# A change to a kernel

A Trainium2 kernel in Tile for eight cores. Each change is traced through the code before it is run; then its result is given, and at the end why.

## The inputs

From the reference program:

~~~python
D_MODEL = 1024
BATCH = 1
SEQ = 1024
DEPTH = 1
HEAD_DIM = 64
N_ATTN_HEADS = 8
N_KV_HEADS = 2
GQA_GROUP = N_ATTN_HEADS // N_KV_HEADS
ATTN_WIDTH = N_ATTN_HEADS * HEAD_DIM
KV_WIDTH = N_KV_HEADS * HEAD_DIM
N_RWKV_HEADS = 8
RWKV_WIDTH = N_RWKV_HEADS * HEAD_DIM
MIX_WIDTH = ATTN_WIDTH + RWKV_WIDTH
WINDOW = 128
BLOCK = 128
DECAY_LORA = 64
ICLR_LORA = 64
GATE_LORA = 128
RWKV_SHIFT_WIDTH = 3 * RWKV_WIDTH + DECAY_LORA + ICLR_LORA + GATE_LORA
IN_WIDTH = ATTN_WIDTH + 2 * KV_WIDTH + RWKV_SHIFT_WIDTH
D_FF = 4 * D_MODEL
RMS_EPS = 1e-6
GN_EPS = 64e-5
L2_EPS = 1e-12
NEG_INF = -1e30
kernel_name = 'hybrid_swa_sink_alibi_rwkv7_block'
_drawn_inputs = setup_float32
def setup_float32(seed: int = 0) -> dict:
    key = jax.random.key(0)
    ks = jax.random.split(key, 20)
    f32 = jnp.float32
    L = DEPTH
    def nrm(k, shape, scale):
        return jax.random.normal(k, shape, f32) * scale
    return {
        'x': nrm(ks[0], (BATCH, SEQ, D_MODEL), 1.0),
        'attn_norm_g': 1.0 + nrm(ks[1], (L, D_MODEL), 0.02),
        'w_in': nrm(ks[2], (L, D_MODEL, IN_WIDTH), D_MODEL ** -0.5),
        'attn_sinks': nrm(ks[3], (L, N_ATTN_HEADS), 1.0),
        'rwkv_mu': jax.random.uniform(ks[4], (L, RWKV_SHIFT_WIDTH), f32),
        'w0': jax.random.uniform(ks[5], (L, RWKV_WIDTH), f32, -4.0, 0.0),
        'w2': nrm(ks[6], (L, DECAY_LORA, RWKV_WIDTH), 0.5 * DECAY_LORA ** -0.5),
        'a0': nrm(ks[7], (L, RWKV_WIDTH), 0.1),
        'a2': nrm(ks[8], (L, ICLR_LORA, RWKV_WIDTH), ICLR_LORA ** -0.5),
        'g2': nrm(ks[9], (L, GATE_LORA, RWKV_WIDTH), GATE_LORA ** -0.5),
        'k_k': 0.85 + nrm(ks[10], (L, RWKV_WIDTH), 0.02),
        'k_a': 1.0 + nrm(ks[11], (L, RWKV_WIDTH), 0.02),
        'r_k': nrm(ks[12], (L, RWKV_WIDTH), 0.1),
        'ln_x_w': 1.0 + nrm(ks[13], (L, RWKV_WIDTH), 0.02),
        'ln_x_b': nrm(ks[14], (L, RWKV_WIDTH), 0.02),
        'w_out': nrm(ks[15], (L, MIX_WIDTH, D_MODEL), MIX_WIDTH ** -0.5),
        'mlp_norm_g': 1.0 + nrm(ks[16], (L, D_MODEL), 0.02),
        'w_up': nrm(ks[17], (L, D_MODEL, D_FF), D_MODEL ** -0.5),
        'w_down': nrm(ks[18], (L, D_FF, D_MODEL), D_FF ** -0.5),
        'final_norm_g': 1.0 + nrm(ks[19], (D_MODEL,), 0.02),
    }
def setup_float32(seed=0):
    import zlib
    import numpy as np
    out = dict(_drawn_inputs(seed))
    spreads = {}
    factors = {'attn_norm_g': 3.44,
     'w2': 3.881,
     'a0': 3.799,
     'k_k': 200.0,
     'k_a': 6.749,
     'ln_x_w': 196.383,
     'ln_x_b': 200.0,
     'mlp_norm_g': 15.977,
     'final_norm_g': 23.154,
     'attn_sinks': 64.0}
    for name, (base, spread) in spreads.items():
        noise = np.random.default_rng([zlib.crc32(name.encode()), seed]).standard_normal(out[name].shape)
        drawn = base * np.exp(spread * noise) if base else spread * noise
        out[name] = __import__('jax').numpy.asarray(drawn.astype(out[name].dtype))
    for name, factor in factors.items():
        out[name] = (out[name] * factor).astype(out[name].dtype)
    return out
def setup_inputs():
    return {k: jnp.asarray(v).astype(jnp.bfloat16) for k, v in setup_float32(0).items()}
~~~

## The kernel

This version passes the check below. Parts that the changes do not touch are left out, as marked.

~~~python
import numpy as np
import ml_dtypes
from concourse import mybir
import concourse.bass as bass
from concourse.libnrt import PhysicalAddress
from concourse.replica_groups import get_dma_mask_from_physical, logical_to_physical_core_id
A = mybir.ActivationFunctionType
O = mybir.AluOpType
X = mybir.AxisListType.X
BF = mybir.dt.bfloat16
F32 = mybir.dt.float32
F16 = mybir.dt.float16
U16 = mybir.dt.uint16
I32 = mybir.dt.int32
GROUPS = [list(range(8))]
CE = -float(np.exp(-0.5))
def input_shard_spec():
    return {}
def _consts():
    bf = ml_dtypes.bfloat16
    i = np.arange(128)
    s, t = i[:, None], i[None, :]
    ident = (s == t)
    strict_u = (s < t)
    incl_u = (s <= t)
    strict_l = (t < s)
    m16 = (s // 16 == t // 16)
    up = []
    for w in (32, 64, 128):
        up.append((s // w == t // w) & (s // (w // 2) != t // (w // 2)) & strict_u)
    bones = np.zeros((128, 2))
    bones[:64, 0] = 1
# ... lines 33 to 47 stand in the diff
    qi = np.arange(128)[:, None]
    kj = np.arange(256)[None, :]
    dist = qi - kj + 128
    bias = np.zeros((2, 128, 8, 256), np.float32)
    for e in range(2):
        ok = (dist >= 0) & (dist < 128)
        if e == 0:
            ok = ok & (kj >= 128)
        for h in range(8):
            bias[e, :, h, :] = np.where(ok, -(2.0 ** -(h + 1)) * dist, -1e30)
    flag = np.zeros((8, 128, 10), np.float32)
# ... lines 59 to 74 stand in the diff
    bias_d = nc.inline_tensor(bias_np, name="bias_d")
    from contextlib import ExitStack
    es = ExitStack()
    with es:
        wp = es.enter_context(tc.sbuf_pool(name="wp", bufs=1))
        cp = es.enter_context(tc.sbuf_pool(name="cp", bufs=1))
        pp = es.enter_context(tc.sbuf_pool(name="pp", bufs=1))
        early_cm = tc.sbuf_pool(name="early", bufs=1)
        sp = early_cm.__enter__()
# ... lines 84 to 86 left out
        def bank(shape, dtype=F32):
            return ps.tile(shape, dtype, name="bk", tag="bk", bufs=4)
        def fbank(shape, dtype=F32):
            return ps.tile(shape, dtype, name="fl", tag="fl", bufs=4)
        def tt(o, a, b, op=O.mult, eng=None):
            (eng or V).tensor_tensor(o, a, b, op=op)
        pid_sp = SY.partition_id()
        x = ins["x"][0]
        xo = cp.tile([128, 1024], BF, name="xo")
        xh = cp.tile([128, 1024], BF, name="xh")
        pos = (pid_sp + 7) // 8
        flag = cp.tile([128, 10], F32, name="flag")
        SY.dma_start(out=xo[:], in_=x[bass.ds(pid_sp * 128, 128), :])
        SY.dma_start(out=xh[:], in_=x[bass.ds(((pid_sp + 7) % 8) * 128, 128), :])
        ident = cp.tile([128, 128], BF, name="ident")
        S.dma_start(out=ident[:], in_=id_d[:, :])
        ident = ident[:]
        prm = cp.tile([64, 128], BF, name="prm")
        rows = lambda ap: ap.rearrange("o (r c) -> (o r) c", c=128)
        S.dma_start(out=prm[0:8, :], in_=rows(ins["attn_norm_g"][:, :]))
        S.dma_start(out=prm[16:30, :], in_=rows(ins["rwkv_mu"][:, :]))
        S.dma_start(out=prm[30:34, :], in_=rows(ins["k_k"][:, :]))
        epst = cp.tile([128, 2], F32, name="epst")
        V.memset(epst[:, 0:1], 1e-6)
        V.memset(epst[:, 1:2], 64e-5)
        wl = cp.tile([128, 2, 512], BF, name="wl")
# ... lines 113 to 130 stand in the diff
        G.memset(T2a[:], 0.0)
        G.memset(T2r[:], 0.0)
        cb = cp.tile([128, cb_np.shape[1]], BF, name="cb")
# ... lines 134 to 144 stand in the diff
        wi = ins["w_in"][0].rearrange("(k p) c -> p k c", p=128)
        def load_win(c0, c1):
            SY.dma_start(out=wbig[:, :, c0:c1], in_=wi[:, :, c0:c1])
        load_win(2304, 2560)
        SY.dma_start(out=flag[:], in_=flag_d[bass.ds(pid_sp, 1), :, :].rearrange("o p f -> (o p) f"))
        for j in (2, 3):
            load_win(768 + 256 * j, 1024 + 256 * j)
        SY.dma_start(out=cb[:], in_=cb_d[:, :])
# ... lines 153 to 156 left out
        bias = cp.tile([128, 2048], BF, name="bias")
        SY.dma_start(out=bias[:], in_=bias_d[bass.ds(pos, 1), :, :].rearrange("o p f -> (o p) f"))
        g2 = cp.tile([128, 512], BF, name="g2")
        SY.dma_start(out=g2[:], in_=ins["g2"][0])
        sink = cp.tile([128, 8], BF, name="sink")
        SY.dma_start(out=sink[:], in_=ins["attn_sinks"][0:1, :].partition_broadcast(128))
        lnw = cp.tile([128, 512], BF, name="lnw")
        SY.dma_start(out=lnw[:], in_=ins["ln_x_w"][0:1, :].partition_broadcast(128))
        lnb = cp.tile([128, 512], BF, name="lnb")
        SY.dma_start(out=lnb[:], in_=ins["ln_x_b"][0:1, :].partition_broadcast(128))
        fng = cp.tile([128, 1024], BF, name="fng")
        SY.dma_start(out=fng[:], in_=ins["final_norm_g"].rearrange("(o d) -> o d", o=1).partition_broadcast(128))
        wo = wp.tile([128, 8, 1024], BF, name="wo")
        wov = ins["w_out"][0]
        for j in range(2):
            SY.dma_start(out=wo[:, 4 * j:4 * j + 4, :], in_=wov[512 * j:512 * j + 512, :].rearrange("(k p) f -> p k f", p=128))
        wu = wp.tile([128, 8, 4096], BF, name="wu")
        wuv = ins["w_up"][0].rearrange("(k p) f -> p k f", p=128)
        def load_wu(j):
            return SY.dma_start(out=wu[:, :, 512 * j:512 * j + 512], in_=wuv[:, :, 512 * j:512 * j + 512])
        for j in range(4):
            load_wu(j)
        dum = cp.tile([128, 4], F32, name="dum")
        S.activation(dum[:, 0:1], epst[:, 0:1], A.Sqrt)
        ss1 = cp.tile([128, 4], F32, name="ss1")
        sst = cp.tile([128, 2], F32, name="sst")
        r1 = cp.tile([128, 2], F32, name="r1")
        jk = wpool.tile([128, 1024], BF, name="jk")
        jk2 = wpool.tile([128, 1024], BF, name="jk2")
        for j, xs in enumerate((xo, xh)):
            S.activation(jk[:, 512 * j:512 * j + 512], xs[:, 0:512], A.Square, accum_out=ss1[:, 2 * j:2 * j + 1])
            V.scalar_tensor_tensor(jk2[:, 512 * j:512 * j + 512], xs[:, 512:1024], 1.0, xs[:, 512:1024], op0=O.mult, op1=O.mult, accum_out=ss1[:, 2 * j + 1:2 * j + 2])
# ... lines 189 to 201 stand in the diff
            for hf in range(2):
                V.tensor_scalar(xn[:, 512 * hf:512 * hf + 512], src[:, 512 * hf:512 * hf + 512], rcol, None, op0=O.mult)
                b = bank([128, 4, 128], BF)
                for k in range(4):
                    PE.transpose(b[:, k, :], xn[:, 512 * hf + 128 * k:512 * hf + 128 * k + 128], ident)
                if hf == 0:
                    tt(hT[:, 0:4, c0:c0 + 128], b[:], pT[:, 0:4].unsqueeze(2).to_broadcast([128, 4, 128]))
                else:
                    for k in range(4):
# ... lines 211 to 220 stand in the diff
        V.tensor_scalar(kc0[:], pT[:, 34:38], -0.5, 1.0, op0=O.mult, op1=O.add)
        def proj_shift(c0, M, dst, mucol, bank=bank):
            b = bank([128, 129])
            for k in range(8):
                PE.matmul(b[0:M, :], wbig[:, k, c0:c0 + M], hT[:, k, 127:256], start=(k == 0), stop=(k == 7))
            u = wpool.tile([128, 128], F32, name="ush", tag="ush", bufs=4)
            S.activation(u[0:M, :], b[0:M, 1:129], A.Copy, scale=omm[0:M, mucol:mucol + 1])
            V.scalar_tensor_tensor(dst, b[0:M, 0:128], pT[0:M, 16 + mucol:17 + mucol], u[0:M, :], op0=O.mult, op1=O.add)
        xl = sp.tile([128, 128], BF, name="xl")
        xg = sp.tile([128, 128], BF, name="xg")
        proj_shift(2304, 128, xl[:], 12)
        proj_shift(2432, 128, xg[:], 13)
        S.activation(xl[0:64, :], xl[0:64, :], A.Tanh)
        zk = wpool.tile([128, 4, 128], BF, name="zk")
        zr = sp.tile([128, 4, 128], BF, name="zr")
        zv = sp.tile([128, 4, 128], BF, name="zv")
        for p in range(4):
# ... lines 238 to 244 stand in the diff
        V.tensor_scalar(sg[:], th[:], 0.5, 0.5, op0=O.mult, op1=O.add)
        kr = wpool.tile([128, 4, 128], BF, name="kr")
        sq = wpool.tile([128, 4, 128], BF, name="sq")
        for p in range(4):
# ... lines 249 to 273 stand in the diff
        En = wpool.tile([128, 4, 129], BF, name="En")
        Ef = sp.tile([128, 4], F32, name="Ef")
        Em = sp.tile([128, 4], F32, name="Em")
        for hf in range(2):
            b = bank([128, 2, 129])
            for q in range(2):
                p = 2 * hf + q
                PE.matmul(b[:, q, :], sg[:, 128 * p:128 * p + 128], tri, start=True, stop=True)
            S.activation(E[:, 2 * hf:2 * hf + 2, :], b[:], A.Exp, scale=CE)
            S.activation(En[:, 2 * hf:2 * hf + 2, :], b[:], A.Exp, scale=-CE)
# ... lines 284 to 291 stand in the diff
        kk = wpool.tile([128, 4, 128], BF, name="kk")
        bb = wpool.tile([128, 4, 128], BF, name="bb")
        tt(kk[:], kr[:], bs2[:])
        tt(bb[:], kk[:], avn[:])
        tt(RA[:, :, 0, :], kk[:], E[:, :, 0:128])
        tt(bt[:], bb[:], En[:, :, 1:129])
        def gram(lt, rhs, bank=bank):
            bks = [bank([128, 4, 128]) for _ in range(2)]
            for p in range(4):
                for hp in range(2):
                    R = slice(64 * hp, 64 * hp + 64)
                    PE.matmul(bks[hp][:, p, :], lt(R, p), rhs(R, p), start=True, stop=True)
            return bks
        def ra0(R, p):
            return RA[R, p, 0, :]
        def ra1(R, p):
            return RA[R, p, 1, :]
# ... lines 309 to 323 stand in the diff
            proj_shift(768 + 1024 + 128 * p, 128, zv[:, p, :], 8 + p, fbank)
        kfac = wpool.tile([128, 4, 128], BF, name="kfac")
        for p in range(4):
            G.tensor_scalar(kfac[:, p, :], tha[:, p, :], kc1[:, p:p + 1], kc0[:, p:p + 1], op0=O.mult, op1=O.add)
        kv_ = sp.tile([128, 4, 128], BF, name="kv_")
        tt(kv_[:], zk[:], kfac[:], eng=G)
        tt(kt[:], kv_[:], En[:, :, 1:129], eng=G)
        tt(RA[:, :, 1, :], zr[:], E[:, :, 1:129])
        dEm = sp.tile([128, 4, 128], BF, name="dEm")
        dEf = sp.tile([128, 4, 128], BF, name="dEf")
        tt(dEm[:], bc(ident, 4), Em[:].unsqueeze(2).to_broadcast([128, 4, 128]), eng=G)
        tt(dEf[:], bc(ident, 4), Ef[:].unsqueeze(2).to_broadcast([128, 4, 128]), eng=G)
        kT = sp.tile([128, 256], BF, name="kT")
        b = fbank([128, 256])
# ... lines 338 to 343 stand in the diff
            for k in range(8):
                PE.matmul(b[:, bl, :], hT[:, k, 128 * bl:128 * bl + 128], wbig[:, k, 640:768], start=(k == 0), stop=(k == 7))
        S.activation(va[:], b[:], A.Copy)
        qT = sp.tile([128, 4, 128], BF, name="qT")
# ... lines 348 to 355 stand in the diff
        V.tensor_scalar(sgx[:], sgx[:], 0.5, 0.5, op0=O.mult, op1=O.add)
        win_cm.__exit__(None, None, None)
        mid_cm = tc.sbuf_pool(name="midp", bufs=1, reuse_waits="tile")
        mp = mid_cm.__enter__()
        def mat(name):
            if name[:2] in ("OT", "WU", "XX", "T1"):
                return mp.tile([128, 8, 128], BF, name=name)
            return mp.tile([128, 8, 128], BF, name=name, tag="m", bufs=7)
        Q0 = mat("Q0")
        tt(Q0[:], D[:], bc(ident, 8), op=O.add, eng=G)
        OT = []
        for i in range(3):
            t = mat("OT%d" % i)
            tt(t[:], T1a[:], bc(mO[i], 8), eng=G)
            OT.append(t)
        def gram_evict(dst, bks, mcol):
            m = bc(cu[:, mcol:mcol + 128], 4)
            for hp in range(2):
                V.copy_predicated(dst[:, H[hp], :], m, bks[hp][:])
        def to_tok(src, nm, rhs):
            d = sp.tile([128, 512], BF, name=nm)
            b = fbank([128, 512])
            for p in range(4):
                PE.matmul(b[:, 128 * p:128 * p + 128], src[:, p, :], rhs(p), start=True, stop=True)
            S.activation(d[:], b[:], A.Copy)
            return d
        flip = [0]
        def mm(name, lts, rhs, add=None):
# ... lines 384 to 415 left out
        for hp in range(2):
            S.activation(XX[:, H[hp], 0:64], b[:].rearrange("t (p h j) -> t h p j", p=4, h=2)[:, hp], A.Copy)
        vt = to_tok(zv, "vt", lambda p: cent)
# ... lines 419 to 424 left out
        for o in range(8):
            hp, p = o // 4, o % 4
# ... lines 427 to 435 left out
        tt(dgf[:], idp.unsqueeze(1).to_broadcast([128, 4, 64]), EfEm[:].unsqueeze(2).to_broadcast([128, 4, 64]), eng=G)
        bht = to_tok(bt, "bht", lambda p: dEf[:, p, :])
        kht = to_tok(kt, "kht", lambda p: dEf[:, p, :])
# ... lines 439 to 442 left out
        WU = mm("WU", PT3, Z3, plus(X1))
        pay = mp.tile([128, 2, 4, 64], BF, name="pay")
        b = bank([128, 2, 4, 64])
        for o in range(8):
            hp, p = o // 4, o % 4
            R = slice(64 * hp, 64 * hp + 64)
            c = slice(128 * p + 64 * hp, 128 * p + 64 * hp + 64)
            PE.matmul(b[R, 1, p, :], kht[:, c], vt[:, c], start=True, stop=False)
            PE.matmul(b[R, 1, p, :], bht[:, c], WU[:, o, 64:128], start=False, stop=True)
            PE.matmul(b[R, 0, p, :], WU[:, o, 0:64], bht[:, c], start=True, stop=True)
        tt(pay[:, 0, :, :], b[:, 0, :, :], dgf[:], op=O.add)
        S.activation(pay[:, 1, :, :], b[:, 1, :, :], A.Copy)
        rcv = mp.tile([128, 8, 512], BF, name="rcv")
        with tc.collective(replica_groups=GROUPS, shared_outs=[rcv[:]], sems=1) as cc:
            (sem,) = cc.sems
            cc.remote_dma_broadcast_einops(rcv[:], pay[:].rearrange("p a b c -> p (a b c)"), remote_sem=sem, repeat="R p f -> S p R f")
            trig = cc.last_trigger
            cc.wait_inc(sem, 16, acquire=[rcv[:]])
        for j in range(4, 8):
# ... lines 462 to 473 stand in the diff
        sinkf = mp.tile([128, 8], F32, name="sinkf")
        es_ = mp.tile([128, 8], F32, name="es_")
        rin = mp.tile([128, 8], F32, name="rin")
        pTt = mp.tile([128, 8, 2, 128], BF, name="pTt")
        V.tensor_copy(sinkf[:], sink[:])
        for q in range(4):
            Q = slice(2 * q, 2 * q + 2)
            b = fbank([128, 2, 256])
# ... lines 482 to 489 stand in the diff
            V.tensor_scalar(nm[:, Q], mx[:], -1.0, None, op0=O.mult)
            for hh in range(2):
                h = 2 * q + hh
                S.activation(pe_[:, h, :], b[:, hh, :], A.Exp, bias=nm[:, h:h + 1], accum_out=dsum[:, h:h + 1])
        tt(es_[:], sinkf[:], nm[:], op=O.add)
        S.activation(es_[:], es_[:], A.Exp)
        tt(dsum[:], dsum[:], es_[:], op=O.add)
        V.reciprocal(rin[:], dsum[:])
        S.activation(dum[:, 2:3], rin[:, 0:1], A.Sqrt)
        for q in range(2):
            b = fbank([128, 4, 2, 128], BF)
            for hh in range(4):
                h = 4 * q + hh
                for bl in range(2):
                    PE.transpose(b[:, hh, bl, :], pe_[:, h, 128 * bl:128 * bl + 128], ident)
            V.tensor_copy(pTt[:, 4 * q:4 * q + 4, :, :], b[:])
        mixT = pp.tile([128, 8, 128], BF, name="mixT")
        b = fbank([128, 8, 64])
        for h in range(8):
            kvh = h // 4
            for bl in range(2):
                PE.matmul(b[:, h, :], pTt[:, h, bl, :], va[:, bl, 64 * kvh:64 * kvh + 64], start=(bl == 0), stop=(bl == 1))
        ob = mp.tile([128, 8, 64], BF, name="ob")
        tt(ob[:], b[:], rin[:].unsqueeze(2).to_broadcast([128, 8, 64]))
        b = fbank([128, 4, 128], BF)
# ... lines 515 to 520 stand in the diff
        tt(gl[:], bg[:], lnw[:])
        rk = mp.tile([128, 4, 128], BF, name="rk")
        tt(rk[:], zr[:], kv_[:], eng=G)
        rkb = mp.tile([128, 4, 2], BF, name="rkb")
        tt(rkb[:], bones.unsqueeze(1).to_broadcast([128, 4, 2]), pT[:, 38:42].unsqueeze(2).to_broadcast([128, 4, 2]))
        bb2 = fbank([128, 8])
        for p in range(4):
            PE.matmul(bb2[:, 2 * p:2 * p + 2], rk[:, p, :], rkb[:, p, :], start=True, stop=True)
        bon = mp.tile([128, 8], F32, name="bon")
        V.tensor_copy(bon[:], bb2[:])
        bv = fbank([128, 512], BF)
        for p in range(4):
            PE.transpose(bv[:, 128 * p:128 * p + 128], zv[:, p, :], ident)
        c0 = mp.tile([128, 8, 64], F32, name="c0")
        tt(c0[:], bv[:].rearrange("p (h i) -> p h i", h=8), bon[:].unsqueeze(2).to_broadcast([128, 8, 64]))
# ... lines 536 to 613 stand in the diff
        wdv = ins["w_down"][0].rearrange("(k p) f -> p k f", p=128)
        wd = [[sp.tile([128, 4, 512], BF, name="wd%d_%d" % (j, hf)) for j in range(8)] for hf in range(2)]
        for hf in range(2):
            for j in range(8):
                SY.dma_start(out=wd[hf][j][:], in_=wdv[:, 4 * j:4 * j + 4, 512 * hf:512 * hf + 512])
        h2 = sp.tile([128, 8, 128], BF, name="h2")
        x1T = sp.tile([128, 8, 128], BF, name="x1T")
        for hf in range(2):
            for i in range(4):
                d = 4 * hf + i
                for k in range(4, 8):
                    PE.matmul(xbk[hf][:, i, :], wo[:, k, 128 * d:128 * d + 128], mixT[:, k, :], start=False, stop=(k == 7), skip_group_check=True)
            if hf == 0:
                tt(h2[:, 0:4, :], xbk[0][:], pT[:, 8:12].unsqueeze(2).to_broadcast([128, 4, 128]))
            else:
                tt(h2[:, 4:6, :], xbk[1][:, 0:2, :], pT[:, 12:14].unsqueeze(2).to_broadcast([128, 2, 128]))
                for i in range(2, 4):
                    S.activation(h2[:, 4 + i, :], xbk[1][:, i, :], A.Copy, scale=pT[:, 12 + i:13 + i])
        for hf in range(2):
            S.activation(x1T[:, H[hf], :], xbk[hf][:], A.Copy)
# ... lines 634 to 638 left out
        for f in range(8):
# ... lines 640 to 647 left out
            if f == 1:
# ... lines 649 to 652 left out
                S.activation(jk[:], x1[:], A.Square, accum_out=ss2[:])
                V.tensor_scalar(r2[:], ss2[:], 1.0 / 1024, 1e-6, op0=O.mult, op1=O.add)
                V.reciprocal(r2[:], r2[:])
# ... lines 656 to 660 left out
        fo = sp.tile([128, 1024], BF, name="fo")
        pieces = [(0, 512), (512, 256), (768, 256)]
        for n, (c0_, w) in enumerate(pieces):
            c = slice(c0_, c0_ + w)
            b = bank([128, 512])
            for f in range(32):
                PE.matmul(b[:, 0:w], aT[:, f, :], wd[c0_ // 512][f // 4][:, f % 4, c0_ % 512:c0_ % 512 + w], start=(f == 0), stop=(f == 31))
            V.scalar_tensor_tensor(x2[:, c], b[:, 0:w], r2[:], x1[:, c], op0=O.mult, op1=O.add)
            S.activation(jk[:, c], x2[:, c], A.Square, accum_out=ss3[:, n:n + 1])
            tt(xg2[:, c], x2[:, c], fng[:, c])
            if n == 0:
                V.tensor_scalar(b3[:], ss3[:, 0:1], 1.0 / 1024, 1e-6, op0=O.mult, op1=O.add)
            elif n == 1:
                V.scalar_tensor_tensor(b3[:], ss3[:, 1:2], 1.0 / 1024, b3[:], op0=O.mult, op1=O.add)
        S.activation(r3[:], ss3[:, 2:3], A.Sqrt, scale=1.0 / 1024, bias=b3[:])
        V.reciprocal(r3[:], r3[:])
        S.activation(fo[:, 0:256], xg2[:, 0:256], A.Copy, scale=r3[:])
# ... lines 678 to 706 stand in the diff
~~~

## The check

Each version is built for the chip and then run in the instruction-level simulator with its race detector on. The run must end, and the outputs must be finite and agree with the reference within bounds. A version can fail by a data race, a semaphore race, a deadlock, NaN or inf, wrong values, a read of memory that it has not written, or a refusal by the build. The simulator fills memory that was never written with NaN and refuses most reads of bytes that still belong to an earlier tile. Tile gives a tile its slot at its first write; tiles of one tag take their slots in the order in which the code first writes them, while other ready work may be reordered; a deadlock over slots is found when the kernel is built.

## Change 1, to the kernel above

~~~diff
--- before.py
+++ after.py
@@ -33,15 +33,12 @@
     bones[64:, 1] = 1
     cent = ident.astype(np.float64) - (s // 64 == t // 64) / 64.0
     idp = (s % 64 == np.arange(64)[None, :])
-    sel = np.zeros((128, 4, 128))
     b8 = np.zeros((128, 4, 8))
     for p in range(4):
         for hp in range(2):
-            sel[2 * p + hp, p, 64 * hp:64 * hp + 64] = 1
             b8[64 * hp:64 * hp + 64, p, 2 * p + hp] = 1
     cb = np.concatenate([m16 & strict_l, m16 & strict_u] + up + [idp, bones, cent], axis=1).astype(np.float32).astype(bf)
     ca = np.concatenate([b8.reshape(128, 32).astype(np.float32).astype(bf).view(np.uint16)], axis=1)
-    sl = sel.reshape(128, 512)[0:8].astype(np.float32).astype(bf)
     cu = np.concatenate([strict_u, incl_u], axis=1).astype(np.uint16)
     c = np.arange(129)[None, :]
     tri = ((s < c).astype(np.float32) - (s < 64).astype(np.float32)).astype(np.float16)
@@ -59,16 +56,15 @@
     for c in range(8):
         flag[c, :, c] = 1
         flag[c, :, 8] = c > 0
-    cb = np.concatenate([cb.view(np.uint16), cu, incl_u.astype(np.float32).astype(bf).view(np.uint16)], axis=1).view(bf)
+    cb = np.concatenate([cb.view(np.uint16), cu, incl_u.astype(np.float32).astype(bf).view(np.uint16), (s == (t + 64) % 128).astype(np.float32).astype(bf).view(np.uint16)], axis=1).view(bf)
     ca = np.concatenate([ca, tri.view(np.uint16), np.zeros((128, 1), np.uint16)], axis=1).view(bf)
-    return cb, ca, sl, ident.astype(np.float32).astype(bf), flag, bias.astype(bf).reshape(2, 128, 2048)
+    return cb, ca, ident.astype(np.float32).astype(bf), flag, bias.astype(bf).reshape(2, 128, 2048)
 def kernel(tc, ins, outs):
     nc = tc.nc
     V, S, G, PE, SY = nc.vector, nc.scalar, nc.gpsimd, nc.tensor, nc.sync
     out = outs[0][0]
-    cb_np, ca_np, sl_np, id_np, flag_np, bias_np = _consts()
+    cb_np, ca_np, id_np, flag_np, bias_np = _consts()
     ca_d = nc.inline_tensor(ca_np, name="ca_d")
-    sl_d = nc.inline_tensor(sl_np, name="sl_d")
     cb_d = nc.inline_tensor(cb_np, name="cb_d")
     id_d = nc.inline_tensor(id_np, name="id_d")
     flag_d = nc.inline_tensor(flag_np, name="flag_d")
@@ -113,18 +109,16 @@
         V.memset(wl[:], 0.0)
         one = cp.tile([1, 128], BF, name="one")
         V.memset(one[:], 1.0)
-        w0r = cp.tile([1, 2, 512], BF, name="w0r")
+        w0r = cp.tile([1, 512], BF, name="w0r")
         G.dma_start(out=prm[34:38, :], in_=rows(ins["k_a"][:, :]))
         G.dma_start(out=prm[8:16, :], in_=rows(ins["mlp_norm_g"][:, :]))
         G.dma_start(out=prm[38:42, :], in_=rows(ins["r_k"][:, :]))
+        G.dma_start(out=prm[42:46, :], in_=rows(ins["a0"][:, :]))
         G.dma_start(out=wl[0:64, 0, :], in_=ins["w2"][0])
         G.dma_start(out=wl[64:128, 1, :], in_=ins["a2"][0])
-        G.dma_start(out=w0r[:, 0, :], in_=ins["w0"][:, :])
-        G.dma_start(out=w0r[:, 1, :], in_=ins["a0"][:, :])
+        G.dma_start(out=w0r[:], in_=ins["w0"][:, :])
         ca = cp.tile([128, ca_np.shape[1]], BF, name="ca")
         G.dma_start(out=ca[:], in_=ca_d[:, :])
-        selt = cp.tile([8, 512], BF, name="selt")
-        G.dma_start(out=selt[:], in_=sl_d[:, :])
         T1r = sp.tile([128, 8, 128], BF, name="T1r")
         T2a = sp.tile([128, 8, 128], BF, name="T2a")
         T2r = sp.tile([128, 8, 128], BF, name="T2r")
@@ -134,11 +128,11 @@
         m16l = cb[:, 0:128]
         m16u = cb[:, 128:256]
         mO = [cb[:, 256 + 128 * i:384 + 128 * i] for i in range(3)]
+        swp = cb[:, 1218:1346]
         idp = cb[:, 640:704]
         bones = cb[:, 704:706]
         cent = cb[:, 706:834]
         cu = cb[:, 834:1090].bitcast(U16)
-        sel = selt[:].rearrange("p (a b) -> p a b", a=4)
         b8 = ca[:, 0:32].rearrange("p (a b) -> p a b", a=4)
         tri = ca[:, 32:161].bitcast(F16)
         wbig = wpool.tile([128, 8, 2560], BF, name="win")
@@ -189,13 +183,12 @@
             tt(sst[:, j:j + 1], ss1[:, 2 * j:2 * j + 1], ss1[:, 2 * j + 1:2 * j + 2], op=O.add)
             S.activation(r1[:, j:j + 1], sst[:, j:j + 1], A.Sqrt, scale=1.0 / 1024, bias=epst[:, 0:1])
             V.reciprocal(r1[:, j:j + 1], r1[:, j:j + 1])
-        S.activation(dum[:, 1:2], r1[:, 1:2], A.Tanh)
         rh = cp.tile([128, 1], F32, name="rh")
         tt(rh[:], r1[:, 1:2], flag[:, 8:9])
         pb = bank([128, 64], BF)
-        PE.transpose(pb[:, 0:42], prm[0:42, :], ident[0:42, 0:42])
-        pT = cp.tile([128, 42], F32, name="pT")
-        V.tensor_copy(pT[:], pb[:, 0:42])
+        PE.transpose(pb[:, 0:46], prm[0:46, :], ident[0:46, 0:46])
+        pT = cp.tile([128, 46], F32, name="pT")
+        V.tensor_copy(pT[:], pb[:, 0:46])
         hT = wpool.tile([128, 8, 256], BF, name="hT")
         def norm_T(src, rcol, c0, nm):
             xn = wpool.tile([128, 1024], BF, name=nm)
@@ -211,10 +204,13 @@
                         S.activation(hT[:, 4 + k, c0:c0 + 128], b[:, k, :], A.Copy, scale=pT[:, 4 + k:5 + k])
         norm_T(xo, r1[:, 0:1], 128, "xno")
         norm_T(xh, rh[:], 0, "xnh")
+        S.activation(dum[:, 1:2], hT[:, 7, 0:1], A.Tanh)
         omm = cp.tile([128, 16], F32, name="omm")
         V.tensor_scalar(omm[:, 0:14], pT[:, 16:30], -1.0, 1.0, op0=O.mult, op1=O.add)
         kng = cp.tile([128, 4], F32, name="kng")
         V.tensor_scalar(kng[:], pT[:, 30:34], -1.0, None, op0=O.mult)
+        a0h = cp.tile([128, 4], F32, name="a0h")
+        V.tensor_scalar(a0h[:], pT[:, 42:46], 0.5, None, op0=O.mult)
         kc1 = cp.tile([128, 4], F32, name="kc1")
         V.tensor_scalar(kc1[:], pT[:, 34:38], 0.5, None, op0=O.mult)
         kc0 = cp.tile([128, 4], F32, name="kc0")
@@ -238,7 +234,7 @@
             proj_shift(768 + 512 + 128 * p, 128, zk[:, p, :], 4 + p)
         bw = bank([128, 512])
         PE.matmul(bw[:], xl[:], wl[:, 0, :], start=True, stop=False)
-        PE.matmul(bw[:], one[:], w0r[:, 0, :], start=False, stop=True)
+        PE.matmul(bw[:], one[:], w0r[:], start=False, stop=True)
         th = wpool.tile([128, 512], F32, name="th")
         S.activation(th[:], bw[:], A.Tanh, scale=0.5)
         sg = wpool.tile([128, 512], F16, name="sg")
@@ -249,25 +245,25 @@
             V.tensor_scalar(kr[:, p, :], zk[:, p, :], kng[:, p:p + 1], None, op0=O.mult)
         for q in range(2):
             tt(sq[:, 2 * q:2 * q + 2, :], kr[:, 2 * q:2 * q + 2, :], kr[:, 2 * q:2 * q + 2, :])
-        bs = bank([8, 128])
-        for p in range(4):
-            PE.matmul(bs[:], b8[:, p, :], sq[:, p, :], start=(p == 0), stop=(p == 3))
-        nv = sp.tile([8, 128], F32, name="nv")
+        bs = bank([128, 8])
+        for p in range(4):
+            PE.matmul(bs[:], sq[:, p, :], b8[:, p, :], start=(p == 0), stop=(p == 3))
+        nv = sp.tile([128, 8], F32, name="nv")
         V.tensor_scalar(nv[:], bs[:], 1e-24, None, op0=O.max)
-        nr = sp.tile([8, 128], F32, name="nr")
-        nt = sp.tile([8, 128], F32, name="nt")
+        nr = sp.tile([128, 8], F32, name="nr")
+        nt = sp.tile([128, 8], F32, name="nt")
         V.tensor_scalar(nr[:].bitcast(I32), nv[:].bitcast(I32), -0.5, 1597463007.0, op0=O.mult, op1=O.add)
-        nrb = sp.tile([8, 128], BF, name="nrb")
+        nrb = sp.tile([128, 8], BF, name="nrb")
         for it in range(2):
             tt(nt[:], nr[:], nr[:])
             V.scalar_tensor_tensor(nt[:], nt[:], -0.5, nv[:], op0=O.mult, op1=O.mult)
             V.scalar_tensor_tensor((nr if it == 0 else nrb)[:], nt[:], 1.5, nr[:], op0=O.add, op1=O.mult)
         ba = bank([128, 4, 128])
         for p in range(4):
-            PE.matmul(ba[:, p, :], wl[:, 1, 128 * p:128 * p + 128], xl[:], start=True, stop=False)
-            PE.matmul(ba[:, p, :], w0r[:, 1, 128 * p:128 * p + 128], one[:], start=False, stop=True)
+            PE.matmul(ba[:, p, :], wl[:, 1, 128 * p:128 * p + 128], xl[:], start=True, stop=True)
         tha = wpool.tile([128, 4, 128], BF, name="tha")
-        S.activation(tha[:], ba[:], A.Tanh, scale=0.5)
+        for p in range(4):
+            S.activation(tha[:, p, :], ba[:, p, :], A.Tanh, scale=0.5, bias=a0h[:, p:p + 1])
         avn = wpool.tile([128, 4, 128], BF, name="avn")
         V.tensor_scalar(avn[:], tha[:], -0.5, -0.5, op0=O.mult, op1=O.add)
         E = wpool.tile([128, 4, 129], BF, name="E")
@@ -284,8 +280,10 @@
             S.activation(Ef[:, 2 * hf:2 * hf + 2], b[:, :, 128], A.Exp, scale=CE)
             S.activation(Em[:, 2 * hf:2 * hf + 2], b[:, :, 0], A.Exp, scale=-CE)
         bs2 = bank([128, 4, 128])
-        for p in range(4):
-            PE.matmul(bs2[:, p, :], sel[:, p, :], nrb[:], start=True, stop=True)
+        nrx = sp.tile([128, 8, 64], BF, name="nrx")
+        V.tensor_copy(nrx[:], nrb[:].unsqueeze(2).to_broadcast([128, 8, 64]))
+        for p in range(4):
+            PE.matmul(bs2[:, p, :], nrx[:, 2 * p:2 * p + 2, :].rearrange("q a b -> q (a b)"), ident, start=True, stop=True)
         RA = sp.tile([128, 4, 2, 128], BF, name="RA")
         bt = sp.tile([128, 4, 128], BF, name="bt")
         kt = sp.tile([128, 4, 128], BF, name="kt")
@@ -309,15 +307,15 @@
         def bc(m, n):
             return m.unsqueeze(1).to_broadcast([128, n, 128])
         H = [slice(0, 4), slice(4, 8)]
+        bU = gram(lambda R, p: bt[R, p, :], ra0)
         bL = gram(ra0, lambda R, p: bt[R, p, :])
-        bU = gram(lambda R, p: bt[R, p, :], ra0)
         D = sp.tile([128, 8, 128], BF, name="D")
         DT = sp.tile([128, 8, 128], BF, name="DT")
         T1a = sp.tile([128, 8, 128], BF, name="T1a")
         for hp in range(2):
+            S.activation(T1a[:, H[hp], :], bU[hp][:], A.Copy)
             tt(D[:, H[hp], :], bL[hp][:], bc(m16l, 4))
-            tt(DT[:, H[hp], :], bU[hp][:], bc(m16u, 4))
-            S.activation(T1a[:, H[hp], :], bU[hp][:], A.Copy)
+            tt(DT[:, H[hp], :], T1a[:, H[hp], :], bc(m16u, 4))
         for p in range(4):
             proj_shift(768 + 128 * p, 128, zr[:, p, :], p, fbank)
         for p in range(4):
@@ -338,6 +336,10 @@
         for k in range(8):
             PE.matmul(b[:], wbig[:, k, 512:640], hT[:, k, :], start=(k == 0), stop=(k == 7))
         S.activation(kT[:], b[:], A.Copy)
+        kTx = sp.tile([128, 256], BF, name="kTx")
+        b = fbank([128, 256])
+        PE.matmul(b[:], swp, kT[:], start=True, stop=True)
+        S.activation(kTx[:], b[:], A.Copy)
         va = sp.tile([128, 2, 128], BF, name="va")
         b = fbank([128, 2, 128])
         for bl in range(2):
@@ -348,8 +350,7 @@
         b = fbank([128, 4, 128])
         for p in range(4):
             for k in range(8):
-                for hh in range(2):
-                    PE.matmul(b[64 * hh:64 * hh + 64, p, :], wbig[:, k, 64 * p + 256 * hh:64 * p + 256 * hh + 64], hT[:, k, 128:256], start=(k == 0), stop=(k == 7), skip_group_check=True)
+                PE.matmul(b[:, p, :], wbig[:, k, 128 * p:128 * p + 128], hT[:, k, 128:256], start=(k == 0), stop=(k == 7))
         S.activation(qT[:], b[:], A.Copy, scale=0.125)
         sgx = sp.tile([128, 128], BF, name="sgx")
         S.activation(sgx[:], xg[:], A.Tanh, scale=0.5)
@@ -462,12 +463,6 @@
             d = load_wu(j)
             tc.add_manual_dep(d.ins, trig.ins.name, mybir.DependencyInfo(mybir.DependencyClass.Sync, mybir.DependencyReason.DATA), reason="after the state exchange")
         rv = rcv[:].rearrange("p r (a b c) -> p r a b c", a=2, b=4)
-        T1x = mat("T1x")
-        bks = gram(lambda R, p: bt[R, p, :], ra1, fbank)
-        for hp in range(2):
-            S.activation(T1x[:, H[hp], :], bks[hp][:], A.Copy)
-        tt(T1r[:], T1x[:], bc(cb[:, 1090:1218], 8), eng=G)
-        gram_evict(T2r, gram(lambda R, p: kt[R, p, :], ra1, fbank), 128)
         nm = mp.tile([128, 8], F32, name="nm")
         pe_ = mp.tile([128, 8, 256], BF, name="pe_")
         dsum = mp.tile([128, 8], F32, name="dsum")
@@ -482,8 +477,9 @@
             PE.matmul(b[:].rearrange("p a b -> p (a b)"), ident, bias[:, 512 * q:512 * q + 512], start=True, stop=False, skip_group_check=True)
             for hh in range(2):
                 h = 2 * q + hh
-                R = slice(64 * (h // 4), 64 * (h // 4) + 64)
-                PE.matmul(b[:, hh, :], qT[R, h % 4, :], kT[R, :], start=False, stop=True, skip_group_check=True)
+                R = slice(64 * hh, 64 * hh + 64)
+                ks = kT if h // 4 == hh else kTx
+                PE.matmul(b[:, hh, :], qT[R, h // 2, :], ks[R, :], start=False, stop=True, skip_group_check=True)
             V.tensor_reduce(nm[:, Q], b[:], axis=X, op=O.max)
             mx = mp.tile([128, 2], F32, name="mx", tag="mx", bufs=4)
             tt(mx[:], nm[:, Q], sinkf[:, Q], op=O.max)
@@ -515,6 +511,12 @@
         for p in range(4):
             PE.transpose(b[:, p, :], ob[:, 2 * p:2 * p + 2, :].rearrange("p a b -> p (a b)"), ident)
         S.activation(mixT[:, 0:4, :], b[:], A.Copy)
+        T1x = mat("T1x")
+        bks = gram(lambda R, p: bt[R, p, :], ra1, fbank)
+        for hp in range(2):
+            S.activation(T1x[:, H[hp], :], bks[hp][:], A.Copy)
+        tt(T1r[:], T1x[:], bc(cb[:, 1090:1218], 8), eng=G)
+        gram_evict(T2r, gram(lambda R, p: kt[R, p, :], ra1, fbank), 128)
         bg = fbank([128, 512])
         PE.matmul(bg[:], sgx[:], g2[:], start=True, stop=True)
         gl = mp.tile([128, 512], F32, name="gl")
@@ -536,78 +538,79 @@
         tt(c0[:], c0[:], lnb[:].rearrange("p (h i) -> p h i", h=8), op=O.add, eng=G)
         c0b = mp.tile([128, 512], BF, name="c0b")
         tt(c0b[:].rearrange("p (h i) -> p h i", h=8), c0[:], bg[:].rearrange("p (h i) -> p h i", h=8))
-        GT = mp.tile([128, 4, 128], BF, name="GT")
-        b = fbank([128, 4, 128])
-        for o in range(8):
-            hp, p = o // 4, o % 4
-            R = slice(64 * hp, 64 * hp + 64)
-            PE.matmul(b[R, p, :], dEm[R, p, R], RA[R, p, 1, :], start=True, stop=False)
-            PE.matmul(b[R, p, :], WU[:, o, 0:64], T1r[:, o, :], start=False, stop=True)
-        S.activation(GT[:], b[:], A.Copy)
-        GTs = mp.tile([128, 7, 512], BF, name="GTs")
-        for i in range(1, 8):
-            V.tensor_scalar(GTs[:, i - 1, :], GT[:].rearrange("p a b -> p (a b)"), flag[:, i:i + 1], None, op0=O.mult)
-        ybk = [fbank([128, 4, 64]) for _ in range(2)]
-        for hp in range(2):
+        with tc.manual_schedule(engines={mybir.EngineType.PE, mybir.EngineType.Activation, mybir.EngineType.DVE}):
+            GT = mp.tile([128, 4, 128], BF, name="GT")
+            b = fbank([128, 4, 128])
+            for o in range(8):
+                hp, p = o // 4, o % 4
+                R = slice(64 * hp, 64 * hp + 64)
+                PE.matmul(b[R, p, :], dEm[R, p, R], RA[R, p, 1, :], start=True, stop=False)
+                PE.matmul(b[R, p, :], WU[:, o, 0:64], T1r[:, o, :], start=False, stop=True)
+            S.activation(GT[:], b[:], A.Copy)
+            GTs = mp.tile([128, 7, 512], BF, name="GTs")
+            for i in range(1, 8):
+                V.tensor_scalar(GTs[:, i - 1, :], GT[:].rearrange("p a b -> p (a b)"), flag[:, i:i + 1], None, op0=O.mult)
+            ybk = [fbank([128, 4, 64]) for _ in range(2)]
+            for hp in range(2):
+                for p in range(4):
+                    o = hp * 4 + p
+                    c = slice(128 * p + 64 * hp, 128 * p + 64 * hp + 64)
+                    PE.matmul(ybk[hp][:, p, :], T1r[:, o, :], WU[:, o, 64:128], start=(p == 0), stop=False, skip_group_check=True)
+                    PE.matmul(ybk[hp][:, p, :], T2r[:, o, :], vt[:, c], start=False, stop=False, skip_group_check=True)
+            xbk = [fbank([128, 4, 128]) for _ in range(2)]
+            for hf in range(2):
+                for i in range(4):
+                    d = 4 * hf + i
+                    PE.matmul(xbk[hf][:, i, :], xo[:, 128 * d:128 * d + 128], ident, start=(i == 0), stop=False, skip_group_check=True)
+                    for k in range(4):
+                        PE.matmul(xbk[hf][:, i, :], wo[:, k, 128 * d:128 * d + 128], mixT[:, k, :], start=False, stop=False, skip_group_check=True)
+            SA = mp.tile([128, 8, 256], BF, name="SA")
+            def st(R, i, p):
+                return rcv[R, 0, 256 + 64 * p:320 + 64 * p] if i == 1 else SA[R, i, 64 * p:64 * p + 64]
+            def y_add(i):
+                for hp in range(2):
+                    R = slice(64 * hp, 64 * hp + 64)
+                    for p in range(4):
+                        PE.matmul(ybk[hp][:, p, :], GTs[R, i - 1, 128 * p:128 * p + 128], st(R, i, p), start=False, stop=(i == 7), skip_group_check=True)
+            for i in range(1, 7):
+                bks = [bank([128, 256]) for _ in range(2)]
+                R1 = slice(64, 128)
+                PE.matmul(bks[1][R1, :], ident[R1, R1], rcv[R1, i, 256:512], start=True, stop=False, skip_group_check=True)
+                for hp in range(2):
+                    R = slice(64 * hp, 64 * hp + 64)
+                    for p in range(4):
+                        PE.matmul(bks[hp][R, 64 * p:64 * p + 64], rv[R, i, 0, p, :], st(R, i, p), start=(hp == 0), stop=True, skip_group_check=True)
+                tt(SA[0:64, i + 1, :], bks[0][0:64, :], rcv[0:64, i, 256:512], op=O.add)
+                S.activation(SA[64:128, i + 1, :], bks[1][64:128, :], A.Copy)
+                if i > 1:
+                    y_add(i - 1)
+            y_add(6)
+            y_add(7)
+            mbk = bank([128, 4, 128])
             for p in range(4):
-                o = hp * 4 + p
-                c = slice(128 * p + 64 * hp, 128 * p + 64 * hp + 64)
-                PE.matmul(ybk[hp][:, p, :], T1r[:, o, :], WU[:, o, 64:128], start=(p == 0), stop=False, skip_group_check=True)
-                PE.matmul(ybk[hp][:, p, :], T2r[:, o, :], vt[:, c], start=False, stop=False, skip_group_check=True)
-        SA = mp.tile([128, 8, 256], BF, name="SA")
-        def st(R, i, p):
-            return rcv[R, 0, 256 + 64 * p:320 + 64 * p] if i == 1 else SA[R, i, 64 * p:64 * p + 64]
-        def y_add(i):
-            for hp in range(2):
-                R = slice(64 * hp, 64 * hp + 64)
-                for p in range(4):
-                    PE.matmul(ybk[hp][:, p, :], GTs[R, i - 1, 128 * p:128 * p + 128], st(R, i, p), start=False, stop=(i == 7), skip_group_check=True)
-        for i in range(1, 7):
-            bks = [bank([128, 256]) for _ in range(2)]
-            R1 = slice(64, 128)
-            PE.matmul(bks[1][R1, :], ident[R1, R1], rcv[R1, i, 256:512], start=True, stop=False, skip_group_check=True)
-            for hp in range(2):
-                R = slice(64 * hp, 64 * hp + 64)
-                for p in range(4):
-                    PE.matmul(bks[hp][R, 64 * p:64 * p + 64], rv[R, i, 0, p, :], st(R, i, p), start=(hp == 0), stop=True, skip_group_check=True)
-            tt(SA[0:64, i + 1, :], bks[0][0:64, :], rcv[0:64, i, 256:512], op=O.add)
-            S.activation(SA[64:128, i + 1, :], bks[1][64:128, :], A.Copy)
-            if i > 1:
-                y_add(i - 1)
-        y_add(6)
-        y_add(7)
-        mbk = bank([128, 4, 128])
-        for p in range(4):
-            PE.matmul(mbk[:, p, :], c0b[:, 128 * p:128 * p + 128], ident, start=(p == 0), stop=False, skip_group_check=True)
-        xbk = [fbank([128, 4, 128]) for _ in range(2)]
-        for hf in range(2):
-            for i in range(4):
-                d = 4 * hf + i
-                PE.matmul(xbk[hf][:, i, :], xo[:, 128 * d:128 * d + 128], ident, start=(i == 0), stop=False, skip_group_check=True)
-                for k in range(4):
-                    PE.matmul(xbk[hf][:, i, :], wo[:, k, 128 * d:128 * d + 128], mixT[:, k, :], start=False, stop=False, skip_group_check=True)
-        yg = mp.tile([128, 512], F32, name="yg")
-        ysq = mp.tile([128, 8], F32, name="ysq")
-        yr = mp.tile([128, 8], F32, name="yr")
-        ro = mp.tile([128, 512], BF, name="ro")
-        def hv(t, hp):
-            return t.rearrange("t (p h i) -> t h p i", p=4, h=2)[:, hp]
-        sqt = [mp.tile([128, 4, 64], BF, name="sqt%d" % hp) for hp in range(2)]
-        S.activation(sqt[1][:], ybk[1][:], A.Square)
-        tt(hv(yg[:], 0), ybk[0][:], hv(gl[:], 0))
-        S.activation(sqt[0][:], ybk[0][:], A.Square)
-        V.tensor_reduce(ysq[:, 4:8], sqt[1][:], axis=X, op=O.add)
-        tt(hv(yg[:], 1), ybk[1][:], hv(gl[:], 1))
-        V.tensor_reduce(ysq[:, 0:4], sqt[0][:], axis=X, op=O.add)
-        for hp in (1, 0):
-            c = slice(4 * hp, 4 * hp + 4)
-            S.activation(yr[:, c], ysq[:, c], A.Sqrt, scale=1.0 / 64, bias=epst[:, 1:2])
-            V.reciprocal(yr[:, c], yr[:, c])
-            tt(hv(ro[:], hp), hv(yg[:], hp), yr[:, c].unsqueeze(2).to_broadcast([128, 4, 64]))
-        for p in range(4):
-            PE.matmul(mbk[:, p, :], ro[:, 128 * p:128 * p + 128], ident, start=False, stop=True, skip_group_check=True)
-        V.tensor_copy(mixT[:, 4:6, :], mbk[:, 0:2, :])
-        S.activation(mixT[:, 6:8, :], mbk[:, 2:4, :], A.Copy)
+                PE.matmul(mbk[:, p, :], c0b[:, 128 * p:128 * p + 128], ident, start=(p == 0), stop=False, skip_group_check=True)
+            yg = mp.tile([128, 512], F32, name="yg")
+            ysq = mp.tile([128, 8], F32, name="ysq")
+            yr = mp.tile([128, 8], F32, name="yr")
+            ro = mp.tile([128, 512], BF, name="ro")
+            def hv(t, hp):
+                return t.rearrange("t (p h i) -> t h p i", p=4, h=2)[:, hp]
+            sqt = [mp.tile([128, 4, 64], BF, name="sqt%d" % hp) for hp in range(2)]
+            S.activation(sqt[1][:], ybk[1][:], A.Square)
+            tt(hv(yg[:], 0), ybk[0][:], hv(gl[:], 0))
+            S.activation(sqt[0][:], ybk[0][:], A.Square)
+            V.tensor_reduce(ysq[:, 4:8], sqt[1][:], axis=X, op=O.add)
+            tt(hv(yg[:], 1), ybk[1][:], hv(gl[:], 1))
+            V.tensor_reduce(ysq[:, 0:4], sqt[0][:], axis=X, op=O.add)
+            for hp in (1, 0):
+                c = slice(4 * hp, 4 * hp + 4)
+                S.activation(yr[:, c], ysq[:, c], A.Sqrt, scale=1.0 / 64, bias=epst[:, 1:2])
+                V.reciprocal(yr[:, c], yr[:, c])
+                tt(hv(ro[:], hp), hv(yg[:], hp), yr[:, c].unsqueeze(2).to_broadcast([128, 4, 64]))
+            for p in range(4):
+                PE.matmul(mbk[:, p, :], ro[:, 128 * p:128 * p + 128], ident, start=False, stop=True, skip_group_check=True)
+            V.tensor_copy(mixT[:, 4:6, :], mbk[:, 0:2, :])
+            S.activation(mixT[:, 6:8, :], mbk[:, 2:4, :], A.Copy)
         mid_cm.__exit__(None, None, None)
         early_cm.__exit__(None, None, None)
         sp = es.enter_context(tc.sbuf_pool(name="late", bufs=1, reuse_waits="tile"))
@@ -678,29 +681,25 @@
         V.tensor_scalar(fo[:, 256:1024], xg2[:, 256:1024], r3[:], None, op0=O.mult)
         SY.dma_start(out=out[0:128, :], in_=fo[:])
         every = wu[:, 0:2, :].rearrange("p a (b f) -> p (a b) f", f=1024)
-        near, lo, hi = every[:, 1:4, :], every[:, 4:8, 0:512], every[:, 4:8, 512:1024]
-        with tc.collective(replica_groups=GROUPS, shared_outs=[wu[:]], sems=3) as cc:
-            s0, s1, s2 = cc.sems
+        W = 256
+        with tc.collective(replica_groups=GROUPS, shared_outs=[wu[:]], sems=4) as cc:
+            sems = cc.sems
             for arm in tc.SwitchCoreId([mybir.EngineType.Pool], n=128):
                 me = arm.logical % 8
                 base = arm.logical - me
                 if me == 0:
-                    def eng(ranks):
-                        return sum(bin(get_dma_mask_from_physical(logical_to_physical_core_id(base + r, 0), int(arm))).count("1") for r in ranks)
+                    n = sum(bin(get_dma_mask_from_physical(logical_to_physical_core_id(base + r, 0), int(arm))).count("1") for r in range(1, 8))
                     cc.wait_entry_barrier(synchronizes=[every])
-                    cc.wait_inc(s0, eng(range(1, 4)), acquire=[near])
-                    cc.wait_inc(s1, eng(range(4, 8)), acquire=[lo])
-                    cc.wait_inc(s2, eng(range(4, 8)), acquire=[hi])
+                    for j in range(4):
+                        cc.wait_inc(sems[j], n, acquire=[every[:, 1:8, W * j:W * j + W]])
                 else:
                     t = logical_to_physical_core_id(base, 0)
                     pa = PhysicalAddress.from_phys(t, node_id=0)
-                    kw = dict(pid=pa.pnc, routing_id=pa.rid, dma_engine_mask=get_dma_mask_from_physical(int(arm), t))
-                    if me < 4:
-                        cc.remote_dma(every[:, me, :], fo[:], remote_sem=s0, **kw)
-                    else:
-                        cc.remote_dma(every[:, me, 0:512], fo[:, 0:512], remote_sem=s1, **kw)
-                        cc.remote_dma(every[:, me, 512:1024], fo[:, 512:1024], remote_sem=s2, **kw)
+                    mask = get_dma_mask_from_physical(int(arm), t)
+                    for j in range(4):
+                        c = slice(W * j, W * j + W)
+                        cc.remote_dma(every[:, me, c], fo[:, c], remote_sem=sems[j], pid=pa.pnc, routing_id=pa.rid, dma_engine_mask=mask)
         orv = out.rearrange("(r p) f -> p r f", p=128)
-        SY.dma_start(out=orv[:, 1:4, :], in_=near)
-        SY.dma_start(out=orv[:, 4:8, 0:512], in_=lo)
-        SY.dma_start(out=orv[:, 4:8, 512:1024], in_=hi)
+        for j in range(4):
+            c = slice(W * j, W * j + W)
+            SY.dma_start(out=orv[:, 1:8, c], in_=every[:, 1:8, c])
~~~

### Trace

1. The hunks in order.
- Constants: `sel`/`sl` go, and a 128-column permutation is appended to `cb`.
- `w0r` becomes [1, 512], `a0` goes to `prm[42:46]`, and `selt` goes.
- `swp = cb[:, 1218:1346]` is added.
- `pT` grows to 46 columns, and the Tanh warm-up moves behind `norm_T`.
- `a0h` is added.
- `bw` reads `w0r[:]`. `bs`, `nv`, `nr`, `nt`, `nrb` become [128, 8], and `ba` gets its bias in the activation.
- `nrx` is added in `sp`, and `bs2` is formed through `ident`.
- `bU` comes before `bL`, and DT is taken from T1a.
- `kTx` is added, using one more `fl` bank.
- `qT` is projected with a full 128-column weight.
- T1x, T1r and T2r move behind mixT.
- The scores use `R = 64*hh` with kT or kTx.
- The GT-to-mixT block enters `manual_schedule`, and `xbk` moves before the scan.
- The final gather gets four semaphores of 256 columns each.

2. Offsets in `cb`. The widths are 128 + 128 + 3·128 = 640, idp to 704, bones to 706, cent to 834, cu to 1090, incl_u to 1218, swp to 1346. The slice 1218:1346 is exact. The tile takes its width from `cb_np.shape[1]`, and `cb` is loaded whole by `SY.dma_start(out=cb[:], ...)`.

3. Is every row of `prm[0:46]` written before the transpose? The DMAs cover 0:8, 8:16, 16:30, 30:34, 34:38, 38:42 and 42:46, with 14 rows for mu (1792/128). The transposed bf16 count of 46 is even, so the word pairing that the Trainium skill's PSUM page warns of leaves no odd tail. `pT[:, 42:46]` is a0 by channel. The activation gives tanh(0.5·ba + 0.5·a0), equal to the old tanh(0.5·(ba + a0)). This closes.

4. The norm. `bs[t, 2p+hp]` sums `sq[:, p, t]` over the 64 channels that `b8` selects. The shapes [128, 8] agree through the two Newton trips, and `nrb` is written at it = 1. `nrx[t, h, j] = nrb[t, h]`. With p = 1 the weight is `nrx[:, 2:4, :]` flattened, and the product with `ident` gives out[m, n] = nrx[n, m]. Channel m below 64 receives head 2 at token n, the rest head 3. This is what `sel` gave.

5. Space. `nrx` adds 1024 bytes per partition, kTx 512, swp 256, and a0h and pT 16 each. Removed are selt 1024, half of w0r 1024, and about 480 each from three fp32 tiles and 240 from nrb. The total falls.

6. Gram order. bU takes two `bk` banks and bL two, all released by the copies below them. T1a is written before DT reads it, for each hp. `gram` writes `bks[hp]`, one bank per half of the contraction rows.

7. Attention indices. `qT[:, p, :]` holds heads 2p and 2p+1, so head h = 2q+hh is at partitions 64·hh of `qT[:, q, :]`, which is `h // 2`. kT holds KV head 0 at 0:64 and KV head 1 at 64:128. kTx has the halves exchanged, since `swp` is a symmetric shift by 64. First trip, h = 0: kT[0:64], KV 0. h = 1: hh = 1, kTx[64:128], KV 0. Middle trip, h = 4: kTx[0:64], KV 1. Last, h = 7: kT[64:128], KV 1. The values are right.

8. Which rows of the PE array do the two matmuls of one q use, and where do they write? `b = fbank([128, 2, 256])` is 2·256·4 = 2048 bytes, exactly one bank. For q = 0:
- The bias matmul, K = 128, uses all rows.
- hh = 0: `qT[0:64, 0, :]`, `kT[0:64, :]`, row tile at 0, writing columns 0 to 255 on all 128 partitions.
- hh = 1: `qT[64:128, 0, :]`, `kTx[64:128, :]`, row tile at 64, writing columns 256 to 511 of the same bank on the same 128 partitions.

9. Does anything order hh = 1 after hh = 0? Neither reads what the other writes, both are on the PE queue, and both operands are ready together. No semaphore wait stands between them in the code. Tile gives two TensorE instructions queue order only, and that is insufficient across row tiles. The Trainium skill's PSUM page says different row tiles cannot access one bank at the same time, that software must synchronise them, and that the collision raises an error or corrupts sums. Its TensorE page says matmuls in distinct row groups run concurrently, starting about 4 ns apart. In-order completion does not help, since both stream their 256 columns at once.

10. Could different quadrants or the full-row bias matmul save it? Both outputs cover all four quadrants. The bias matmul comes before both and does not stand between them. The old lines had `R = slice(64 * (h // 4), ...)`: for q = 0 and 1 both heads used rows 0:64, for q = 2 and 3 both used 64:128, so one bank saw one half-array row tile. The new lines break that on each of the four trips.

11. Other row-tiled writers. `y_add` writes `ybk[hp]` with rows of hp only, the scan writes `bks[hp][R, ...]`, and GT's half-row matmuls write `b[R, ...]`, so hp = 0 and 1 reach different banks or quadrants. None repeats the conflict.

12. Slots under `manual_schedule`. The `fl` order is bg, bb2, bv, GT's b, ybk0, ybk1, xbk0, xbk1. With four slots, ybk0, ybk1, xbk0 and xbk1 together need the slots of bg (last read by c0b), bb2 (read by bon), bv (read by c0) and GT's b (read by the GT copy). Each reader is earlier in the code. In the scan, trip i = 1 reads `rcv`, trip 2 reads SA[2] written in trip 1, `y_add(1)` follows, and trip 6 writes SA[7] before `y_add(7)`. No cycle shows.

13. Moved T1x and T2r. The grams read bt, kt and RA from `early`, still open. T1r and T2r are written before GT and ybk read them.

14. Gather. Each of seven senders sends slice j to `sems[j]`, and rank 0 waits for the sum of their mask bits. Each semaphore has one wait, which needs all of its increments. The acquired slices `every[:, 1:8, W*j:W*j+W]` match the four output reads. This closes.

15. Weighing. The indices, offsets, slots and semaphores hold. The one fault is the adjacent score matmuls from row tiles 0 and 64 into one PSUM bank, met at q = 0 and repeated. Their bytes are disjoint, so the forecast is a PSUM bank conflict found by the race detector, not wrong values. The doubt is whether the simulator flags this pair.

Verdict before the run: it fails with a data race (chance of passing: 14 in 100).

### Result

The version failed with a data race.

~~~text
concourse.bass_interp.WorkerRaceCondition: Worker process crashed during simulation: 1 (exit code 1), 2 (exit code 1), 3 (exit code 1), 4 (exit code 1), 5 (exit code 1), 6 (exit code 1), 7 (exit code 1), 8 (exit code 1)
Worker 1 raised bass_rust.PsumBankConflict: PSUM bank conflict (core 0): PE WRITE(fl_980) and the earlier PE WRITE(fl_980) both use PSUM bank 4, partitions 0-31, and nothing orders them: the earlier instruction is PE instruction #644 and engine PE is only synchronized with PE instructions through #560. PSUM collision: two Tensor Engine matmuls from different row tiles (stationary operands at SBUF partitions 0 and 64, tiling mode 64x128) write the same PSUM bank quadrant (partitions 0-127 and 0-127) without ordering. The PE array runs different row tiles of one tiling mode concurrently; on trn2 [cut]
Prior Instruction I-982 :  PE Matmult out=[dt.float32@fl_980_set:[[512, 128], [1, 256]]] in=[dt.bfloat16@kT_546_set:[[256, 64], [1, 256]], dt.bfloat16@qT_580_set:[[512, 64], [1, 128]]] start_tensor_calc=False stop_tensor_calc=True tile_size=(64, 128) tile_position=(0, 0) ldweights=False  layer=timed_kernel
Current Instruction I-983 :  PE Matmult out=[dt.float32@fl_980_set+256:[[512, 128], [1, 256]]] in=[dt.bfloat16@kTx_557_set+16384:[[256, 64], [1, 256]], dt.bfloat16@qT_580_set+32768:[[512, 64], [1, 128]]] start_tensor_calc=False stop_tensor_calc=True tile_size=(64, 128) tile_position=(64, 0) ldweights=False  update:S[PE_88]+=3 layer=timed_kernel
Prior Instruction Traceback:
File "kernel.py", line 482, in kernel
PE.matmul(b[:, hh, :], qT[R, h // 2, :], ks[R, :], start=False, stop=True, skip_group_check=True)
~~~

## Trying a fix

Steps 8 and 9 found this. I-982 (`kT`, tile_position (0, 0)) and I-983 (`kTx`, tile_position (64, 0)) are head 0 and head 1 of trip q = 0, written to columns 0 and 256 of `fl_980`, bank 4, all partitions. Each bank needs heads of one row half.

~~~diff
--- before.py
+++ after.py
@@ -473,18 +473,22 @@
         V.tensor_copy(sinkf[:], sink[:])
         for q in range(4):
-            Q = slice(2 * q, 2 * q + 2)
+            g, par = q // 2, q % 2
+            nmq = nm[:].rearrange("p (a b) -> p a b", b=2)[:, 2 * g:2 * g + 2, par]
+            skq = sinkf[:].rearrange("p (a b) -> p a b", b=2)[:, 2 * g:2 * g + 2, par]
             b = fbank([128, 2, 256])
-            PE.matmul(b[:].rearrange("p a b -> p (a b)"), ident, bias[:, 512 * q:512 * q + 512], start=True, stop=False, skip_group_check=True)
             for hh in range(2):
-                h = 2 * q + hh
-                R = slice(64 * hh, 64 * hh + 64)
-                ks = kT if h // 4 == hh else kTx
+                h = 4 * g + 2 * hh + par
+                PE.matmul(b[:, hh, :], ident, bias[:, 256 * h:256 * h + 256], start=(hh == 0), stop=False, skip_group_check=True)
+            R = slice(64 * par, 64 * par + 64)
+            ks = kT if g == par else kTx
+            for hh in range(2):
+                h = 4 * g + 2 * hh + par
                 PE.matmul(b[:, hh, :], qT[R, h // 2, :], ks[R, :], start=False, stop=True, skip_group_check=True)
-            V.tensor_reduce(nm[:, Q], b[:], axis=X, op=O.max)
+            V.tensor_reduce(nmq, b[:], axis=X, op=O.max)
             mx = mp.tile([128, 2], F32, name="mx", tag="mx", bufs=4)
-            tt(mx[:], nm[:, Q], sinkf[:, Q], op=O.max)
-            V.tensor_scalar(nm[:, Q], mx[:], -1.0, None, op0=O.mult)
+            tt(mx[:], nmq, skq, op=O.max)
+            V.tensor_scalar(nmq, mx[:], -1.0, None, op0=O.mult)
             for hh in range(2):
-                h = 2 * q + hh
+                h = 4 * g + 2 * hh + par
                 S.activation(pe_[:, h, :], b[:, hh, :], A.Exp, bias=nm[:, h:h + 1], accum_out=dsum[:, h:h + 1])
         tt(es_[:], sinkf[:], nm[:], op=O.add)
~~~

The banks now hold heads (0, 2), (1, 3), (4, 6), (5, 7), each from one row half, with the same operands per head. The two full-row bias matmuls fill 512 columns; only the first clears the written-bits. Bank and byte counts stay the same. The new risk is the step of two in `nm` and `sinkf`. The larger doubt is a fault further on, in `manual_schedule` or the gather with four semaphores, that the early stop hid. Chance of passing: 77 in 100.

The patched version passed the check.

The pass confirms that one row half per bank clears the conflict and that the strided `nm` and `sinkf` views work; the patched version was not run on a chip. It cures the fault: the pairing changes and no wait is added. The parity layout and `kTx` stay; given up are the overlap of two row tiles inside a bank and one wider bias matmul per trip, now two. The printed code shows no other place to mend.

## Why change 1 failed

The deciding rule stands in the message and in the Trainium skill's PSUM page: different row tiles of one tiling mode may not write one bank quadrant unsynchronized, and disjoint columns do not help. Before the change, `R = slice(64 * (h // 4), ...)` gave both heads of a bank the same row tile. A chip would be harmed: the page measured error 1004 at four or more columns per matmul, and these write a half bank each.

The trace in hindsight. The forecast was right, and by the true cause. Steps 8 and 9 decided it, and both hold; step 10 named the old slice that had protected the bank.

Step 5's savings, "and about 480 each from three fp32 tiles and 240 from nrb", hold. From [8, 128] to [128, 8] an fp32 row falls from 512 to 32 bytes, and nrb from 256 to 16, so the total does fall.

The result settles step 15's doubt whether the simulator flags the pair. The failing run was built and simulated, so no deadlock over slots was found, as step 12 said; the patched version keeps the lines of steps 12 and 14 and bears both out.

To carry over. When a change alters which partitions the operands of matmuls over part of the array's rows start at, list for each PSUM bank the row tiles that write it; two different row tiles of one tiling mode in one bank and quadrant with nothing but queue order between them can collide, even in disjoint columns.
